# A change to a kernel

A Trainium2 kernel in raw Bass. Each change is traced through the code before it is run; then its result is given, and at the end why.

## The inputs

From the reference program:

~~~python
D_MODEL = 1024
BATCH = 1
SEQ = 512
DEPTH = 2
N_EVEN = (DEPTH + 1) // 2
N_ODD = DEPTH // 2
MLA_HEADS = 8
MLA_Q_RANK = 384
MLA_KV_RANK = 256
MLA_NOPE = 64
MLA_ROPE = 32
MLA_V = 64
MLA_QK = MLA_NOPE + MLA_ROPE
Q_BLOCK = 128
RET_HEADS = 8
RET_DK = 64
RET_DV = 64
RET_CHUNK = 128
RET_DECAY_BASE = 5.0
GLA_HEADS = 4
GLA_DK = 128
GLA_DV = 256
GLA_GATE_RANK = 16
GLA_TAU = 16.0
GLA_CHUNK = 64
D_FF = 2816
CONV_W = 3
ROPE_THETA = 10000.0
EPS = 1e-6
EVEN_SPLIT = (MLA_Q_RANK, MLA_KV_RANK, MLA_ROPE,
              RET_HEADS * RET_DK, RET_HEADS * RET_DK, RET_HEADS * RET_DV, RET_HEADS * RET_DV)
EVEN_IN = MLA_Q_RANK + MLA_KV_RANK + MLA_ROPE + 2 * RET_HEADS * RET_DK + 2 * RET_HEADS * RET_DV
EVEN_OUT = MLA_HEADS * MLA_V + RET_HEADS * RET_DV
ODD_SPLIT = (GLA_HEADS * GLA_DK, GLA_HEADS * GLA_DK, GLA_HEADS * GLA_DV, GLA_HEADS * GLA_DV,
             GLA_GATE_RANK, GLA_GATE_RANK)
ODD_OUT = GLA_HEADS * GLA_DV
D_MIX = D_MODEL
FOX_HEADS = 8
N_GROUPS = 4
def setup_inputs(seed=0):
    out = dict(first_inputs(seed))
    for name, value in second_inputs(seed + 1).items():
        if name != "x":
            out[name + "_2"] = value
    return out
def setup_inputs(seed=0):
    import zlib
    import numpy as np
    out = dict(_drawn_inputs(seed))
    spreads = {}
    factors = {'mla_q_norm': 8.0,
     'mla_kv_norm': 8.0,
     'mla_q_head_norm': 8.0,
     'mla_k_head_norm': 8.0,
     'ret_out_norm': 13.175,
     'gla_b_gate_fwd': 2.996,
     'gla_b_gate_bwd': 3.142,
     'gla_out_norm': 12.255,
     'ffn_conv_b': 2.75,
     's5_a_re_2': 64.0,
     's5_a_im_2': 31.928,
     's5_log_dt_2': 36.304,
     's5_b_re_2': 45.888,
     's5_b_im_2': 49.872,
     's5_c_re_2': 48.296,
     's5_c_im_2': 51.496,
     's5_b_glu_2': 200.0,
     'mlstm_conv_b_2': 48.455,
     'mlstm_i_bias_2': 64.0,
     'moe_b_group_2': 27.109,
     'moe_b_expert_2': 27.149,
     'ffn_norm': 4.205}
    for name, (base, spread) in spreads.items():
        noise = np.random.default_rng([zlib.crc32(name.encode()), seed]).standard_normal(out[name].shape)
        drawn = base * np.exp(spread * noise) if base else spread * noise
        out[name] = jnp.asarray(drawn.astype(out[name].dtype))
    for name, factor in factors.items():
        out[name] = (out[name] * factor).astype(out[name].dtype)
    return out
~~~

## The kernel

This version passes the check below. Parts that the changes do not touch are left out, as marked.

~~~python
from contextlib import ExitStack
import numpy as np
import concourse.bass as bass
from concourse import mybir
ALU = mybir.AluOpType
ACT = mybir.ActivationFunctionType
F32 = mybir.dt.float32
F16 = mybir.dt.float16
U32 = mybir.dt.uint32
I32 = mybir.dt.int32
AX = mybir.AxisListType.X
S = 512
D = 1024
KT = 8
FF = 22
# ... lines 16 to 23 left out
ALPHA = 4.0 ** 0.25
# ... lines 25 to 40 left out
for _name, _w in (
    ("ident", 128), ("nident", 128), ("ones", 128), ("bd64", 128), ("rot64", 128), ("rot96", 128),
    ("maskn", 128), ("maskt", 128), ("mf", 128), ("mb", 128), ("causal", 128),
    ("oh", 64),
):
    CST[_name] = (_n, _w)
    _n += _w
NCST = _n
# ... lines 49 to 61 stand in the diff
        self.hi, self.lo, self.ready, self.inv, self.t_inv = hi, lo, ready, inv, t_inv
class Queues:
    def __init__(self, sem):
        self.make = sem
        self.q = {k: [] for k in ("pe", "act", "dve", "pool", "sp")}
        self.waited = {k: {} for k in self.q}
        self.last = {k: None for k in self.q}
        self.stage = 0
        self.fresh()
    def fresh(self):
        self.sem = {k: self.make(f"s_{k}{self.stage}") for k in ("pe", "act", "dve", "pool")}
        self.count = {k: 0 for k in self.sem}
        self.stage += 1
    def put(self, k, fn, after, sig=True):
        waits = []
        if k in ("act", "dve", "pool"):
            after = [*after, self.last[k]]
        for t in after:
            if t is None:
                continue
            if isinstance(t[0], tuple):
                self.put_waits(k, t, waits)
                continue
            s, v = t
            if self.waited[k].get(id(s), 0) < v:
                self.waited[k][id(s)] = v
                waits = [w for w in waits if w[0] is not s] + [t]
        tok = None
        if sig:
            self.count[k] += 1
            tok = (self.sem[k], self.count[k])
            self.last[k] = tok
        self.q[k].append((waits, fn, (tok[0], 1) if sig else None))
        return tok
    def put_waits(self, k, pair, waits):
        for s, v in pair:
            if self.waited[k].get(id(s), 0) < v:
                self.waited[k][id(s)] = v
                waits.append((s, v))
    def dma(self, k, out, in_, sem, value, after=()):
        waits = []
        for t in after:
            if t is not None and self.waited[k].get(id(t[0]), 0) < t[1]:
# ... lines 105 to 110 stand in the diff
    def run(self, k, e):
        for waits, fn, inc in self.q[k]:
            for s, v in waits:
                e.wait_ge(s, v)
            if fn is not None:
                ins = fn(e)
                if inc is not None:
                    ins.then_inc(*inc)
    def tt(self, out, a, b, op, *after, eng="dve"):
        return self.put(eng, lambda e: e.tensor_tensor(out, a, b, op), after)
    def ts(self, out, a, s1, s2, op0, op1, *after, eng="dve"):
        if s2 is None:
            return self.put(eng, lambda e: e.tensor_scalar(out, a, s1, None, op0), after)
        return self.put(eng, lambda e: e.tensor_scalar(out, a, s1, s2, op0, op1), after)
    def stt(self, out, a, s, b, op0, op1, *after):
        return self.put("dve", lambda e: e.scalar_tensor_tensor(out, a, s, b, op0, op1), after)
    def scan(self, out, d0, d1, init, op0, op1, *after):
        return self.put("dve", lambda e: e.tensor_tensor_scan(out, d0, d1, init, op0, op1), after)
    def rmax(self, out, a, *after):
        return self.put("dve", lambda e: e.tensor_reduce(out, a, AX, ALU.max), after)
    def rsum(self, out, a, *after):
        return self.put("dve", lambda e: e.tensor_reduce(out, a, AX, ALU.add), after)
    def recip(self, out, a, *after):
        return self.put("dve", lambda e: e.reciprocal(out, a), after)
    def cp(self, out, a, *after, eng="dve"):
        return self.put(eng, lambda e: e.tensor_copy(out, a), after)
    def cpred(self, out, mask, a, *after):
        return self.put("dve", lambda e: e.copy_predicated(out, mask, a), after)
    def memset(self, out, v, *after, eng="pool"):
        return self.put(eng, lambda e: e.memset(out, v), after)
    def act(self, out, a, f, *after, scale=1.0, bias=0.0, total=None):
        if total is not None:
            return self.put("act", lambda e: e.activation(out, a, f, bias=bias, scale=scale, accum_out=total), after)
        return self.put("act", lambda e: e.activation(out, a, f, bias=bias, scale=scale), after)
    def over_partitions(self, out, a, *after):
        return self.put("pool", lambda e: e.partition_all_reduce(out, a, 128, bass.bass_isa.ReduceOp.add), after)
    def mm(self, out, lhsT, rhs, start, stop, *after, sig=False, loose=False):
        return self.put("pe", lambda e: e.matmul(out, lhsT, rhs, start=start, stop=stop,
                                                 skip_group_check=loose), after, sig)
    def tr(self, out, a, ident, *after, sig=False):
        return self.put("pe", lambda e: e.transpose(out, a, ident), after, sig)
    def group(self, out, pairs, *after, start=True, stop=True, loose=False, each=None):
        t = None
        for i, (w, r) in enumerate(pairs):
            last = i == len(pairs) - 1
            own = after if i == 0 else ()
            if each is not None:
                own = (*own, each[i])
            t = self.mm(out, w, r, start and i == 0, stop and last, *own, sig=last, loose=loose)
        return t
class Build:
    def __init__(self, nc, ins, out):
        self.nc, self.ins, self.out = nc, ins, out
        self.ctx = ExitStack()
    def sb(self, name, shape, dt=F32):
        return self.ctx.enter_context(self.nc.sbuf_tensor(name, shape, dt))
    def sem(self, name):
        return self.ctx.enter_context(self.nc.semaphore(name))
    def col(self, name, i=0, p0=0, p1=128, n=1):
        a = COL[name][0] + i
        return self.cols[p0:p1, a:a + n]
    def cst(self, name, p=128, a=0, n=None):
        c, w = CST[name]
        n = w if n is None else n
        return self.csts[0:p, c + a:c + a + n]
    def setup(self, phases):
        nc = self.nc
        self.X = self.sb("X", [128, KT, S])
        self.T = self.sb("T", [128, NT, S])
        self.WK = self.T
        self.H = self.T[:, 42:50, :]
        self.AS = self.sb("AS", [128, 2 * KT, S], F16)
        self.raw = self.sb("raw", [128, 2, SLOT])
        self.WS = self.sb("WS", [128, 2, 2, SLOT], F16)
        self.junk = self.sb("junk", [128, 1024], F16)
        self.cols = self.sb("cols", [128, NCOL])
        self.csts = self.sb("csts", [128, NCST])
        self.small = self.sb("small", [128, 320])
        self.sc = self.sb("sc", [128, 96])
        self.PB = [self.ctx.enter_context(nc.psum_tensor(f"PB{i}", [128, S], F32)) for i in range(8)]
# ... lines 191 to 196 stand in the diff
        self.t_x = p.dma("sp", self.X[:, :, :], self.ins["xT"].rearrange("(t p) s -> p t s", p=128), s0[0], 16)
        self.t_csts = p.dma("sp", self.csts[:, :], self.ins["csts"], s0[1], 16)
        self.fr = [()] * 8
        for k in ("pe", "act", "dve", "pool"):
            p.wait_all(k, [self.t_csts, self.t_cols, self.t_x])
# ... lines 202 to 209 left out
        self.at = 0
# ... lines 211 to 223 left out
        self.t_gain = self.scale_of(self.sc[:, 56:63], 10, self.sc[:, 64:71], self.sc[:, 72:79], self.sc[:, 80:87], t)
# ... lines 225 to 227 left out
        ti, si = tmp.bitcast(I32), s.bitcast(I32)
# ... lines 229 to 234 left out
    def load_chunk(self, i):
# ... lines 236 to 240 left out
        self.raw_tok[i] = self.p.dma("sp", out, src, self.raw_sem[i % 2], 16 * (i // 2 + 1), self.raw_free.get(i - 2, ()))
# ... lines 242 to 247 left out
        st, ar, tot, s, inv, tmp = (self.sc[:, c + a:c + b] for a, b in ((0, 4), (4, 8), (8, 9), (9, 10), (10, 11), (11, 12)))
        raw = [self.raw[:, j, n * q:n * q + n] for q in range(4)]
        hi = [self.WS[:, j, 0, n * q:n * q + n] for q in range(4)]
        lo = [self.WS[:, j, 1, n * q:n * q + n] for q in range(4)]
# ... lines 252 to 267 left out
        for _ in range(n):
# ... lines 269 to 281 left out
        sc = self.sc[:, c:c + 1]
# ... lines 283 to 291 left out
    def side(self, name, out, *after):
        self.n_side += 1
        return self.p.dma("pool", out, self.ins[name], self.sem(f"dv{self.n_side}"), 16, after)
    def flat(self, t0, t1, n, p=128):
        return self.T[0:p, t0:t1, :].rearrange("p a b -> p (a b)")[:, 0:n]
    def barrier(self):
        p = self.p
        now = [p.last[k] for k in ("pe", "act", "dve", "pool") if p.last[k] is not None]
        for k in ("pe", "act", "dve", "pool"):
            p.wait_all(k, now)
        p.fresh()
        self.fr = [()] * 8
    def rstd(self, out, bank, n, eps, rows, *after):
        p = self.p
        t = p.act(out, bank, ACT.Ln, *after, scale=1.0 / n, bias=eps)
        return p.act(out, out, ACT.Exp, t, scale=-0.5)
# ... lines 308 to 317 left out
        self.fr[bank] = (t,)
# ... lines 319 to 326 left out
        s, inv = self.sc[:, 64 + which:65 + which], self.sc[:, 72 + which:73 + which]
        hi = [self.AS[:, i, :] for i in range(KT)]
        lo = [self.AS[:, KT + i, :] for i in range(KT)]
        ready = []
        read = [(), ()]
# ... lines 332 to 342 left out
        small = self.small
# ... lines 344 to 347 left out
        p, small, sc = self.p, self.small, self.sc
# ... lines 349 to 352 left out
    def parts(self, tiles, ready, log2n=19):
        p = self.p
        s, inv, t = self.operand_scale(tiles, log2n, ready)
        hi = [self.AS[:, i, :] for i in range(KT)]
        lo = [self.AS[:, KT + i, :] for i in range(KT)]
        got = []
# ... lines 359 to 362 left out
    def parts_in_place(self, first, n, log2n, t):
        p = self.p
        s, inv, t = self.scale_from(n, log2n, t)
        hi, lo, got = [], [], []
        for i in range(first, first + n):
            v = self.T[:, i - 1, :].bitcast(F16)
            hi.append(v[:, 0:S])
            lo.append(v[:, S:2 * S])
            b = p.act(hi[-1], self.T[:, i, :], ACT.Identity, t, *got[-1:], scale=s)
            got.append(p.stt(lo[-1], self.T[:, i, :], s, hi[-1], ALU.mult, ALU.subtract, b))
        return Split(hi, lo, got, inv, t)
    def layernorm(self, row):
        p, X, PB = self.p, self.X, self.PB
        tmp = [self.WK[:, 36 + i, :] for i in range(4)]
        now = p.last["dve"]
        m = p.group(PB[0][:, :], [(self.cst("ones"), X[:, i, :]) for i in range(KT)], now, *self.fr[0])
        mu = p.act(tmp[3], PB[0][:, :], ACT.Copy, m, scale=1.0 / D)
        self.fr[0] = (mu,)
        used = [(), ()]
        for i in range(KT):
            c = p.tt(X[:, i, :], X[:, i, :], tmp[3], ALU.subtract, mu)
            t = p.act(tmp[i % 2], X[:, i, :], ACT.Square, c, *used[i % 2])
            m = p.mm(PB[1][:, :], self.cst("ones"), tmp[i % 2], i == 0, i == KT - 1, t,
                     *(self.fr[1] if i == 0 else ()), sig=True)
# ... lines 387 to 404 stand in the diff
        n = 0
        for t0 in range(first, first + n_tiles, per):
            t1 = min(t0 + per, first + n_tiles)
            i, wh, wl, sc, t_sc = self.chunk(name, t0, t1, kt, act)
            extra = begin(t0, t1, sc, t_sc) if begin else None
            t_w = self.part_tok[i]
# ... lines 411 to 446 left out
    def add_out(self, name, act, kt=KT, banks=(4, 5, 6, 7)):
        p, X = self.p, self.X
        def use(t, b, m, sc, extra):
            return (p.stt(X[:, t, :], self.PB[b][:, :], sc, X[:, t, :], ALU.mult, ALU.add, m),)
        self.project(name, 0, 8, kt, act, banks, use)
    def grow(self, *after):
        for i in range(KT):
            t = self.p.ts(self.X[:, i, :], self.X[:, i, :], ALPHA, None, ALU.mult, None, *after, eng="pool")
        return t
# ... lines 456 to 473 left out
    def given(self):
        return self.parts([self.X[:, i, :] for i in range(KT)], [None] * KT)
    def even0(self):
        p, X, H, WK, PB = self.p, self.X, self.H, self.WK, self.PB
# ... lines 478 to 488 left out
        tp = p.dma("sp", posi, self.ins["posb"], self.sem("dpos"), 16)
# ... lines 490 to 495 left out
            def use(i, b, m, sc, extra):
                j = i % 4
                raw = raw_tile[i % 2]
                c = p.act(raw, PB[b][:, :], ACT.Identity, m, *roped.get(i % 2, ()), scale=sc)
                rb = 6 + i % 2
                r = p.mm(PB[rb][:, :], self.cst("rot64"), raw, True, True, c, *self.fr[rb], sig=True)
                a = p.tt(dst[j], raw, c64, ALU.mult, c, t_rope)
                s = p.tt(tmp[4], PB[rb][:, :], s64, ALU.mult, r)
                self.fr[rb] = (s,)
                roped[i % 2] = (a, r)
                p.tt(dst[j], dst[j], tmp[4], ALU.add, a, s)
                return (c,)
# ... lines 508 to 520 left out
        wide = self.AS[:, :, :].rearrange("p a b -> p (a b)").bitcast(F32)
# ... lines 522 to 530 left out
        p, H, PB, sm = self.p, self.H, self.PB, self.small
# ... lines 532 to 540 left out
        t_lg = p.tt(lg, lg, e, ALU.subtract, t, a)
        R = w[0][:, :]
        flat = self.WK[:, 22:24, :].rearrange("p a b -> p (a b)")[:, 0:896]
# ... lines 544 to 551 left out
        st = [w[i] for i in range(8, 12)]
        sq, r, nrm = w[12], w[13], w[14]
        read = [(), ()]
# ... lines 555 to 585 left out
        p, H, WK, PB, sm = self.p, self.H, self.WK, self.PB, self.small
# ... lines 587 to 592 left out
        sq, rs, qn, tr, raw, rc = (WK[:, i, :] for i in range(22, 28))
        mcol = [sm[:, 64:68], sm[:, 68:72]]
        t_one = [p.memset(kT[i][96:97, :], 1.0) for i in range(2)][-1]
# ... lines 596 to 604 left out
        t_v = t
        scale = 96.0 ** -0.5
# ... lines 607 to 609 left out
        side = [()]
# ... lines 611 to 632 left out
        ready = make(0)
# ... lines 634 to 665 left out
        p, WK, PB = self.p, self.WK, self.PB
        act = self.normed(f"ffn{layer}", 2 * layer + 1, [WK[:, 36 + i, :] for i in range(3)])
        hid = [WK[:, 1 + i, :] for i in range(FF)]
        cv = [WK[:, 24 + i, :] for i in range(3)]
        tap = [self.small[:, 6 * i:6 * i + 6].rearrange("p (j t) -> p j t", j=3) for i in range(2)]
        done, sums = [], []
# ... lines 672 to 677 left out
        def use(t, b, m, sc, extra):
            i = t // 2
            ps = PB[b]
            if t % 2 == 0:
                c = cv[i % 3]
                w = [extra[0][:, j, i % 2:i % 2 + 1] for j in range(3)]
                a = p.act(c, ps[:, :], ACT.Identity, m, extra[1], *(done[i - 3:i - 2] if i >= 3 else ()), scale=w[1],
                          bias=self.col(f"cb{layer}", i))
                a = p.stt(c[:, 1:S], ps[:, 0:S - 1], w[0], c[:, 1:S], ALU.mult, ALU.add, a)
                a = p.stt(c[:, 0:S - 1], ps[:, 1:S], w[2], c[:, 0:S - 1], ALU.mult, ALU.add, a)
                gate[i] = p.act(c, c, ACT.Silu, a)
                return (a,)
            d = p.stt(hid[i], ps[:, :], sc, cv[i % 3], ALU.mult, ALU.mult, m, gate[i])
            done.append(d)
            sums.append(p.act(self.junk[:, 0:S], hid[i], ACT.Square, d, total=self.small[:, 256 + i:257 + i]))
            return (d,)
# ... lines 694 to 697 left out
        p, X, H, WK, PB, sm = self.p, self.X, self.H, self.WK, self.PB, self.small
# ... lines 699 to 705 left out
        sc = 128.0 ** -0.5
# ... lines 707 to 721 left out
        wide = self.AS[:, :, :].rearrange("p a b -> p (a b)").bitcast(F32)[0:32, 0:1024]
        tw = self.side("w_gate", wide)
        wg = wide.rearrange("p (d n) -> p d n", d=2)
        T = [WK[:, i, :] for i in range(25, 42)]
        at = T[0:2]
# ... lines 727 to 847 left out
    def even1(self):
        p, X, H, WK, PB, sm = self.p, self.X, self.H, self.WK, self.PB, self.small
        xs = [X[:, i, :] for i in range(KT)]
# ... lines 851 to 855 left out
        t1, t2, one = WK[0:8, 21, :], WK[0:8, 22, :], WK[0:8, 23, :]
        t_v1 = p.memset(vaug, 1.0)
        t_one = p.memset(one, 1.0)
        wf = self.flat(33, 34, 64).rearrange("p (k e) -> p k e", k=8)
        tw = self.side("w_fox_f", self.flat(33, 34, 64))
# ... lines 861 to 877 left out
        self.fr[4] = (t,)
        t = self.log_sigmoid(c, c, t1, t2, (t,))
        t = p.scan(t1, one, c, 0.0, ALU.mult, ALU.add, t, t_one)
        cum = t1
        self.barrier()
        self.fox(fq, fk, vaug, cum)
        self.barrier()
# ... lines 885 to 893 stand in the diff
        kT = [WK[:, 26, :], WK[:, 27, :]]
        pT = [WK[:, i, :] for i in range(28, 32)]
        rc = WK[:, 32, :]
        fsel = self.flat(33, 35, 1024, 8)
        t_fs = self.side("foxsel", fsel)
        mcol = [sm[:, 64:68], sm[:, 68:72]]
        for i in range(2):
# ... lines 901 to 903 left out
            t_one = p.memset(kT[i][64:65, :], 1.0)
        used = [(), ()]
        pt_read = [()] * 4
        def make(h):
            r0 = 64 * (h % 2)
            j = h % 2
            cb = 6 + j
            a = p.act(qT[j][0:64, :], fq[h // 2][r0:r0 + 64, :], ACT.Copy, *used[j])
            b = p.cp(kT[j][0:64, :], fk[h // 2][r0:r0 + 64, :], *used[j])
            m = p.mm(PB[cb][:, :], fsel[:, 128 * h:128 * h + 128], cum, True, False, t_fs, *self.fr[cb], sig=True,
                     loose=True)
# ... lines 915 to 917 left out
        ready = make(0)
# ... lines 919 to 953 left out
    def s5(self, u):
        p, H, WK, PB, sm = self.p, self.H, self.WK, self.PB, self.small
# ... lines 956 to 961 left out
        (dt, mag, th, k, r, cs, sn, nre, nim, den, zr, zi, f, t1) = (
            sm[:, 16 * i:16 * i + 16] for i in range(14))
        are, aim = self.col("a_re", n=16), self.col("a_im", n=16)
        M, A, SB = ALU.mult, ALU.add, ALU.subtract
# ... lines 966 to 995 left out
        bbr, bbi, tx, bbrT, bbiT, T = (WK[:, i, :] for i in range(0, 6))
# ... lines 997 to 1003 left out
        for b, src, dst, t in ((0, bbr, bbrT, t_r), (1, bbi, bbiT, t_i)):
# ... lines 1005 to 1013 left out
        co, si, wr, wi, x1, x2, ph = W2[0]
        ph2 = WK[:, 21, :]
        hr = [WK[:, 22, :], WK[:, 24, :]]
        hi = [WK[:, 23, :], WK[:, 25, :]]
        ys = [WK[:, i, :] for i in range(26, 30)]
        read = [(), ()]
        for st in range(16):
# ... lines 1021 to 1058 left out
        act = self.parts(ys, ty, 18)
        def use(i, b, m, s_, extra):
            a = p.act(x1 if i % 2 else x2, PB[b][:, :], ACT.Sigmoid, m, p.last["dve"], scale=s_,
                      bias=self.col("b_glu", i))
# ... lines 1063 to 1094 stand in the diff
        def softmax(src):
            mx, ex, sn = tile(4), tile(4, 4), tile(4)
            p.rmax(mx, src)
            t = p.tt(ex, src, wide(mx), SB)
# ... lines 1099 to 1114 left out
        gv, goh = top(gp)
        pick, el = tile(4, 4), tile(4, 4)
        for g in range(4):
            dst = el if g == 0 else pick
            p.tt(dst, lg[:, :, 4 + 4 * g:8 + 4 * g], wide(goh[:, :, g]), M)
            if g:
                p.tt(el, el, pick, A)
        ep = softmax(el)
        v1, oh1 = top(ep)
# ... lines 1124 to 1171 stand in the diff
        M, A, SB, MX = ALU.mult, ALU.add, ALU.subtract, ALU.max
        qk = [WK[:, i, :] for i in range(16)]
        vv = WK[:, 16:24, :].rearrange("p (q a) b -> p q (a b)", q=4)
        og = [WK[:, i, :] for i in range(24, 32)]
        wg = self.flat(41, 42, 512).rearrange("p (k e) -> p k e", k=8)
        tw = self.side("w_mgate", self.flat(41, 42, 512))
# ... lines 1178 to 1183 left out
        def conv(i, b, m, sc, extra):
            ps, c = PB[b], qk[i]
# ... lines 1186 to 1200 left out
        one = WK[0:8, 40, :]
        t_one = p.memset(one, 1.0)
        t_i = p.ts(ig, PB[4][0:8, :], self.col("ib", 0, 0, 8), None, A, None, m)
        t = p.act(z, PB[4][32:40, :], ACT.Identity, m, bias=self.col("fb", 0, 32, 40))
        self.fr[4] = (t, t_i)
# ... lines 1206 to 1217 left out
        sel = self.flat(40, 42, 1024, 8)
        t_sel = self.side("sel8", sel)
# ... lines 1220 to 1222 left out
        sc = 128.0 ** -0.5
# ... lines 1224 to 1250 left out
        den = WK[0:8, 37, :]
        t = p.act(den, PB[5][0:8, :], ACT.Abs, m)
        p.tt(den, den, en, MX, t, t_en)
        t = p.recip(den, den)
        for h in range(8):
            mb = 6 + h % 2
            m = p.mm(PB[mb][:, :], sel[:, 128 * h:128 * h + 128], den, True, True, t, *self.fr[mb], sig=True)
            x = p.tt(H[:, h, :], H[:, h, :], PB[mb][:, :], M, m)
# ... lines 1259 to 1267 stand in the diff
        now = [p.last[k] for k in ("pe", "act", "dve", "pool") if p.last[k] is not None]
        s = self.sem("dout")
        t = p.dma("sp", self.out.rearrange("(t p) s -> p t s", p=128), self.X[:, :, :], s, 16, now)
        p.wait_all("sp", [t])
        with self.nc.Block() as block:
            @block.sync
            def _(e):
                p.run("sp", e)
            @block.tensor
            def _(e):
                p.run("pe", e)
            @block.scalar
            def _(e):
                p.run("act", e)
            @block.vector
            def _(e):
                p.run("dve", e)
            @block.gpsimd
            def _(e):
                p.run("pool", e)
def build(nc, ins, out, phases=Build.PHASES):
# ... lines 1289 to 1295 stand in the diff
            elif name == "even0":
                b.even0()
# ... lines 1298 to 1308 stand in the diff
    nt = -(-n // 128)
    out = np.zeros((k, nt * 128), w.dtype)
    out[:, :n] = w
    out = out.reshape(k // 128, 128, nt, 128).transpose(2, 1, 0, 3)
    return np.ascontiguousarray(out if order is None else out[order])
def pair_up(a, b):
    ta, tb = tiles_of(a), tiles_of(b)
    return np.ascontiguousarray(np.stack([ta, tb], 1).reshape(-1, *ta.shape[1:]))
# ... lines 1317 to 1319 left out
def constants():
    c = np.zeros((128, NCST), np.float32)
    def at(name):
# ... lines 1323 to 1329 left out
    for name, lo, hi, size, half in (("rot64", 0, 128, 64, 32), ("rot96", 64, 96, 32, 16)):
# ... lines 1331 to 1339 left out
    at("mf")[:] = same & (i[:, None] <= i[None])
    at("mb")[:] = same & (i[:, None] > i[None])
    at("causal")[:] = i[:, None] <= i[None]
    for h in range(8):
# ... lines 1344 to 1354 stand in the diff
def layout(**a):
    f32 = np.float32
    a = {k: np.asarray(v) for k, v in a.items()}
    out = {}
# ... lines 1359 to 1366 stand in the diff
        n = -(-v.size // 128)
        full = np.zeros(n * 128, f32)
        full[:v.size] = v
        c = COL[name][0] + i
        cols[:, c:c + n] = full.reshape(n, 128).T
# ... lines 1372 to 1423 left out
    out["w_gate"] = g.reshape(32, -1)
    out["w_out_odd"] = tiles_of(a["w_out_odd"][0])
    for l in range(2):
        up = a["ffn_w_up"][l]
        out[f"w_up{l}"] = pair_up(up[:, :2816], up[:, 2816:])
# ... lines 1429 to 1437 stand in the diff
    for name, v in (("s5_br", a["s5_b_re_2"][0]), ("s5_bi", a["s5_b_im_2"][0])):
        m = np.zeros((16, 2, 64, 2, 16), f32)
        for g2 in range(2):
            m[:, g2, :, g2, :] = v[g2::2]
        out[name] = np.ascontiguousarray(m.transpose(1, 2, 0, 3, 4)).reshape(128, -1)
    for name, v in (("s5_cr", a["s5_c_re_2"][0]), ("s5_ci", a["s5_c_im_2"][0])):
        m = np.zeros((2, 64, 16, 128), f32)
        for st in range(16):
# ... lines 1446 to 1449 left out
    out["w_glu"] = tiles_of(a["s5_w_glu_2"][0])
    out["w_out_even_2"] = tiles_of(a["even_w_out_2"][0])
    w = a["odd_w_in_2"][0]
    out["w_in_odd_2"] = tiles_of(w[:, :4096])
# ... lines 1454 to 1457 left out
    out["w_out_odd_2"] = tiles_of(a["odd_w_out_2"][0])
# ... lines 1459 to 1464 left out
    ins = {k: nc.dram_tensor(f"in_{k}", v.shape, mybir.dt.from_np(v.dtype), kind="ExternalInput").ap()
           for k, v in arrays.items()}
# ... lines 1467 to 1470 left out
~~~

## The check

Each version is built for the chip and then run in the instruction-level simulator with its race detector on. The run must end, and the outputs must be finite and agree with the reference within bounds. A version can fail by a data race, a semaphore race, a deadlock, NaN or inf, wrong values, a read of memory that it has not written, or a refusal by the build. The simulator fills memory that was never written with NaN and refuses most reads of bytes that still belong to an earlier tile. The race detector takes semaphore waits and drains, with what follows from them, as order. Queue order serves between TensorE's matmuls and transposes, except in the row-tile case below; on another engine it does not order a compute instruction's write after an earlier compute instruction's read, whatever the distance. It also counts as data races, when nothing orders them, two engines on one PSUM bank and 32-partition quadrant, reads included; two matmuls from different row tiles of one tiling mode into one bank and quadrant; and two Pool instructions in which different Q7 cores both read or both write the same 16 partitions, the cores being counted from each operand's start partition. A wait on an engine's compute instruction covers its earlier compute instructions. Most reads of SBUF or PSUM bytes last written under another tensor's name are refused, padding included.

## Change 1, to the kernel above

~~~diff
--- before.py
+++ after.py
@@ -49,13 +49,12 @@
 WEIGHTS = (
     ("w_in_even", 22, 8), ("w_out_even", 8, 8), ("w_up0", 44, 8), ("w_down0", 8, 22),
     ("w_in_odd", 25, 8), ("w_out_odd", 8, 8), ("w_up1", 44, 8), ("w_down1", 8, 22),
-    ("w_in_even_2", 16, 8), ("w_glu", 4, 4), ("w_out_even_2", 8, 8), ("moe_up0", 64, 8), ("moe_down0", 8, 32),
-    ("w_in_odd_2", 32, 8), ("w_out_odd_2", 8, 8), ("moe_up1", 64, 8), ("moe_down1", 8, 32),
+    ("w_in_even_2", 16, 8), ("w_glu", 4, 4), ("w_out_even_2", 8, 8), ("w_in_odd_2", 32, 8), ("w_out_odd_2", 8, 8),
 )
 PHASE_OF = {
     "even0": ("w_in_even", "w_out_even"), "ffn0": ("w_up0", "w_down0"), "odd0": ("w_in_odd", "w_out_odd"),
     "ffn1": ("w_up1", "w_down1"), "even1": ("w_in_even_2", "w_glu", "w_out_even_2"),
-    "moe0": ("moe_up0", "moe_down0"), "odd1": ("w_in_odd_2", "w_out_odd_2"), "moe1": ("moe_up1", "moe_down1"),
+    "moe0": (), "odd1": ("w_in_odd_2", "w_out_odd_2"), "moe1": (),
 }
 class Split:
     def __init__(self, hi, lo, ready, inv, t_inv):
@@ -105,6 +104,15 @@
                 self.waited[k][id(t[0])] = t[1]
                 waits.append(t)
         self.q[k].append((waits, lambda e: e.dma_start(out, in_), (sem, 16)))
+        return (sem, value)
+    def gather(self, out, table, rows, sem, value, *after):
+        waits = []
+        for t in after:
+            if t is not None and self.waited["pool"].get(id(t[0]), 0) < t[1]:
+                self.waited["pool"][id(t[0])] = t[1]
+                waits.append(t)
+        at = bass.IndirectOffsetOnAxis(rows, 0)
+        self.q["pool"].append((waits, lambda e: e.indirect_dma_start(out, None, table, at), (sem, 16)))
         return (sem, value)
     def wait_all(self, k, after):
         self.q[k].append((list(after), None, None))
@@ -191,6 +199,7 @@
         self.p = Queues(self.sem)
         self.raw_sem = [self.sem(f"dw{i}") for i in range(2)]
         self.n_side = 0
+        self.named = {}
         s0 = [self.sem(f"di{i}") for i in range(3)]
         p = self.p
         self.t_cols = p.dma("sp", self.cols[:, :], self.ins["cols"], s0[2], 16)
@@ -387,18 +396,10 @@
             used[i % 2] = (m,)
         t = self.rstd(tmp[2], PB[1][:, :], D, self.col("eps5"), 128, m)
         self.fr[1] = (t,)
-        s, inv = self.sc[:, 68 + row:69 + row], self.sc[:, 76 + row:77 + row]
-        hi = [self.AS[:, i, :] for i in range(KT)]
-        lo = [self.AS[:, KT + i, :] for i in range(KT)]
-        got = []
         for i in range(KT):
             c = p.stt(X[:, i, :], X[:, i, :], self.col("lng", 8 * row + i), tmp[2], ALU.mult, ALU.mult, t)
-            a = p.act(X[:, i, :], X[:, i, :], ACT.Identity, c, bias=self.col("lnb", 8 * row + i))
-            if row < 3:
-                a = p.act(hi[i], X[:, i, :], ACT.Identity, a, self.t_gain, scale=s)
-                got.append(p.stt(lo[i], X[:, i, :], s, hi[i], ALU.mult, ALU.subtract, a))
+            p.act(X[:, i, :], X[:, i, :], ACT.Identity, c, bias=self.col("lnb", 8 * row + i))
         self.barrier()
-        return Split(hi, lo, got, inv, self.t_gain) if row < 3 else None
     def project(self, name, first, n_tiles, kt, act, banks, use, begin=None):
         p = self.p
         per = min(4, SLOT // (kt * 128))
@@ -885,9 +886,11 @@
         self.s5(u)
         self.barrier()
         self.grow()
+        weights = self.moe_weights(0)
         self.add_out("w_out_even_2", self.parts([H[:, i, :] for i in range(KT)], [None] * KT))
         self.barrier()
-        return self.layernorm(0)
+        self.layernorm(0)
+        return weights
     def fox(self, fq, fk, vaug, cum):
         p, H, WK, PB, sm = self.p, self.H, self.WK, self.PB, self.small
         qT = [WK[:, 24, :], WK[:, 25, :]]
@@ -1063,32 +1066,85 @@
             p.tt(H[:, 4 + i, :], ys[i], x1 if i % 2 else x2, M, a)
             return (a,)
         self.project("w_glu", 0, 4, 4, act, (0, 1, 2, 3), use)
-    def moe(self, layer, act):
-        p, X, H, WK, PB, sm = self.p, self.X, self.H, self.WK, self.PB, self.small
+    def turn_of(self, name):
+        sem, n = self.named.get(name) or (self.sem(name), 0)
+        self.named[name] = (sem, n + 16)
+        return sem, n + 16
+    def moe_weights(self, layer):
+        p = self.p
+        gu = [self.flat(8 * i, 8 * i + 8, 4096) for i in range(3)]
+        dn = [self.flat(24 + 4 * i, 28 + 4 * i, 2048) for i in range(3)]
+        t_gu, t_dn = {}, {}
+        now = [p.last[k] for k in ("pe", "act", "dve", "pool")]
+        for b in range(3):
+            t_gu[b] = p.dma("sp", gu[b], self.ins[f"moe_up{layer}"][128 * b:128 * b + 128, :], *self.turn_of(f"u{b}"), now)
+            t_dn[b] = p.dma("sp", dn[b], self.ins[f"moe_down{layer}"][128 * b:128 * b + 128, :], *self.turn_of(f"d{b}"), now)
+        return gu, dn, t_gu, t_dn
+    def moe(self, layer, weights=None):
+        p, X, T, PB, sm = self.p, self.X, self.T, self.PB, self.small
+        NE, NB = 16, 23
+        nc = self.nc
+        gu, dn, t_gu, t_dn = weights or self.moe_weights(layer)
         xs = [X[:, i, :] for i in range(KT)]
-        M, A, SB = ALU.mult, ALU.add, ALU.subtract
-        wr = self.flat(41, 42, 160).rearrange("p (k e) -> p k e", k=8)
-        tw = self.side(f"w_route{layer}", self.flat(41, 42, 160))
-        sel = self.flat(42, 46, 2048, 16)
-        t_sel = self.side("sel", sel)
+        M, A, SB, MX = ALU.mult, ALU.add, ALU.subtract, ALU.max
+        rows_d = nc.dram_tensor(f"moe_x{layer}", (S, D), F32, kind="Internal").ap()
+        out_d = nc.dram_tensor(f"moe_y{layer}", (NB * 128, D), F32, kind="Internal").ap()
+        xg = [self.flat(36 + 2 * i, 38 + 2 * i, 1024) for i in range(2)]
+        xT = [self.flat(40 + 2 * i, 42 + 2 * i, 1024) for i in range(2)]
+        hid = [T[:, 44, 256 * i:256 * i + 256] for i in range(2)]
+        sl = [T[:, 45, 256 * i:256 * i + 256] for i in range(2)]
+        hT = [T[:, 46, 256 * i:256 * i + 256] for i in range(2)]
+        wr = T[:, 47, 0:160].rearrange("p (k e) -> p k e", k=8)
+        slot = T[:, 48, :]
+        xrow = self.AS[:, :, :].rearrange("p a b -> p (a b)").bitcast(F32).rearrange("p (q d) -> p q d", q=4)
+        xflat = X[:, :, :].rearrange("p a b -> p (a b)")
+        onehot = xflat[:, 0:2048].bitcast(F16).rearrange("p (k s) -> p k s", k=8)
+        yst = [xflat[:, 2048 + 1024 * i:3072 + 1024 * i] for i in range(2)]
+        tw = self.side(f"w_route{layer}", T[:, 47, 0:160])
         for q in range(4):
             m = p.group(PB[7][:, 20 * q:20 * q + 20],
                         [(xs[k][:, 128 * q:128 * q + 128], wr[:, k, :]) for k in range(KT)], tw,
                         *(self.fr[7] if q == 0 else ()))
-        t_grown = self.grow(m, *act.ready)
-        off = [0]
-        def tile(*shape):
+        t_lg = m
+        t_row = []
+        for q in range(4):
+            got = []
+            for half in range(2):
+                b = 2 * (q % 2) + half
+                for i in range(4):
+                    m = p.tr(PB[b][:, 128 * i:128 * i + 128], xs[4 * half + i][:, 128 * q:128 * q + 128], self.cst("ident"),
+                             *(self.fr[b] if i == 0 else ()), sig=i == 3)
+                t = p.act(xrow[:, q, 512 * half:512 * half + 512], PB[b][:, :], ACT.Copy, m)
+                self.fr[b] = (t,)
+                got.append(t)
+            t_row.append(p.dma("sp", rows_d[128 * q:128 * q + 128, :], xrow[:, q, :],
+                               *self.turn_of(f"r{q}"), got))
+        x_read = m
+        off = [0, 0]
+        def tile(*shape, wide=False):
             n = int(np.prod(shape))
-            a = sm[:, off[0]:off[0] + n]
-            off[0] += n
+            a = (T[:, 49, :] if wide else sm)[:, off[wide]:off[wide] + n]
+            off[wide] += n
             if len(shape) == 2:
                 return a.rearrange("p (a b) -> p a b", a=shape[0])
             if len(shape) == 3:
                 return a.rearrange("p (a b c) -> p a b c", a=shape[0], b=shape[1])
             return a
+        ni = tile(64, wide=True)
+        nint = ni.bitcast(I32)
+        si = sl[0].bitcast(I32)
+        t = p.put("pool", lambda e: e.iota(slot.bitcast(I32), [[1, S]], base=0, channel_multiplier=0), ())
+        t_slot = p.cp(slot, slot.bitcast(I32), t, eng="pool")
+        t = p.put("pool", lambda e: e.iota(nint[:, 0:NE], [[1, NE]], base=0, channel_multiplier=0), ())
+        t = p.put("pool", lambda e: e.iota(nint[:, 32:36], [[128, 4]], base=0, channel_multiplier=1), ())
+        num, tok = ni[:, 0:NE], ni[:, 32:36]
+        t = p.cp(num, nint[:, 0:NE], eng="pool")
+        t = p.cp(tok, nint[:, 32:36], eng="pool")
+        tok16 = tile(2, wide=True).bitcast(F16)
+        t_num = p.cp(tok16, tok, eng="pool")
         lg = tile(4, 20)
         t = p.tt(lg, PB[7][:, 0:80].rearrange("p (a b) -> p a b", a=4),
-                 self.col(f"mb{layer}", n=20).unsqueeze(1).to_broadcast([128, 4, 20]), A, m)
+                 self.col(f"mb{layer}", n=20).unsqueeze(1).to_broadcast([128, 4, 20]), A, t_lg)
         self.fr[7] = (t,)
         def wide(a, n=4):
             return a.unsqueeze(2).to_broadcast([128, 4, n])
@@ -1124,48 +1180,206 @@
         rest = tile(4, 4)
         p.stt(rest, oh1, -2.0, ep, M, A)
         v2, oh2 = top(rest)
+        one = [tile(4, 4, 4, wide=True) for _ in range(2)]
+        both = tile(4, 16, wide=True)
+        for a, oh in zip(one, (oh1, oh2)):
+            for g in range(4):
+                t = p.tt(a[:, :, g, :], oh, wide(goh[:, :, g]), M)
+        pairs = [a.rearrange("p q g e -> p q (g e)") for a in one]
+        t = p.tt(both, pairs[0], pairs[1], A, t)
+        r3 = lambda a: a.rearrange("p (q e) -> p q e", q=4)
+        flat = both.rearrange("p q e -> p (q e)")
+        upto, all_ = PB[6][:, 0:64], PB[6][:, 64:80]
+        p.mm(upto, self.cst("causal"), flat, True, False, t, *self.fr[6], loose=True)
+        for q in range(3):
+            for r in range(q + 1, 4):
+                p.mm(upto[:, 16 * r:16 * r + 16], self.cst("ones"), both[:, q, :], False, q == 2, loose=True)
+        for q in range(4):
+            m = p.mm(all_, self.cst("ones"), both[:, q, :], q == 0, q == 3, loose=True, sig=q == 3)
         den = tile(4)
         p.tt(den, v1, v2, A)
         p.recip(den, den)
         p.tt(den, den, gv, M)
         p.tt(v1, v1, den, M)
-        p.tt(v2, v2, den, M)
-        p.tt(oh1, oh1, wide(v1), M)
-        p.tt(oh2, oh2, wide(v2), M)
-        p.tt(oh1, oh1, oh2, A)
-        cb = tile(4, 4, 4)
-        for g in range(4):
-            t = p.tt(cb[:, :, g, :], oh1, wide(goh[:, :, g]), M)
-        cbT = WK[0:16, 36, :]
+        t_v = p.tt(v2, v2, den, M)
+        more, end, far, one16 = (tile(16, wide=True) for _ in range(4))
+        p.memset(one16, 1.0, eng="dve")
+        p.ts(end, all_, -1.0, 0.0, A, MX, m)
+        p.cp(far.bitcast(I32), end)
+        p.ts(end.bitcast(I32), far.bitcast(I32), 7, None, ALU.logical_shift_right, None)
+        p.cp(more, end.bitcast(I32))
+        p.scan(end, one16, more, 0.0, M, A)
+        p.tt(far, end, more, SB)
+        p.tt(far, far, num, SB, t_num)
+        p.ts(far, far, float(NE - 1), 128.0, A, M)
+        p.ts(one16, num, 128.0, -1.0, M, A)
+        at, over = tile(4, 16, wide=True), tile(4, 16, wide=True)
+        q16 = lambda a: a.unsqueeze(1).to_broadcast([128, 4, 16])
+        p.ts(over, r3(upto), 128.5, None, ALU.is_gt, None)
+        p.tt(over, over, q16(far), M)
+        t = p.tt(at, r3(upto), q16(one16), A)
+        self.fr[6] = (t,)
+        p.tt(at, at, over, A)
+        pos, rel = tile(2, 4, wide=True), tile(8, wide=True)
+        for a, ps in zip(pairs, (pos[:, 0, :], pos[:, 1, :])):
+            p.tt(a, a, at, M)
+            p.rsum(ps, a)
+        pos = pos.rearrange("p k q -> p (k q)")
+        pos_i, w_i, x_i = (sm[:, o:o + n].bitcast(U32) for o, n in ((256, 8), (264, NB - NE), (288, NB)))
+        t_pos = p.cp(pos_i, pos)
+        w_f = tile(NB - NE, wide=True)
+        cmp_ = T[:, 47, 192:192 + 16 * (NB - NE)].rearrange("p (b e) -> p b e", b=NB - NE)
+        for b in range(NB - NE):
+            p.ts(cmp_[:, b, :], end, float(b), None, ALU.is_le, None)
+        p.rsum(w_f, cmp_)
+        p.ts(w_f, w_f, 15.0, 128.0, ALU.min, M)
+        p.ts(w_f, w_f, tok[:, 0:1], None, A, None)
+        t_w = p.cp(w_i, w_f)
+        one_read, t_ids, t_one = [x_read], {}, {}
+        def match(r, k0, k1):
+            for k in range(k0, k1):
+                if k == 0:
+                    p.ts(rel, pos, float(512 * r), None, SB, None)
+                t_one[r] = p.ts(onehot[:, k, :], slot, rel[:, k:k + 1], None, ALU.is_equal, None, t_slot, *one_read)
+        def ids(r):
+            n = min(4, NB - 4 * r)
+            for b in range(4 * r, 4 * r + n):
+                c = 128 * (b - 4 * r)
+                for k in range(8):
+                    m = p.mm(PB[7][:, b:b + 1], onehot[:, k, c:c + 128], tok16[:, k % 4:k % 4 + 1], k == 0, k == 7,
+                             t_one[r], t_num, *self.fr[7], loose=True, sig=k == 7)
+            one_read[0] = m
+            t_ids[r] = p.cp(x_i[:, 4 * r:4 * r + n], PB[7][:, 4 * r:4 * r + n], m)
+        t_x, gu_read, dn_read, xg_read, y_done = {}, {}, {}, {}, {}
+        def load(b, to, table, name, read):
+            if b < NE:
+                return p.dma("sp", to[b % 3], self.ins[table][128 * b:128 * b + 128, :], *self.turn_of(f"{name}{b % 3}"),
+                             [read[b - 3]])
+            return p.gather(to[b % 3], self.ins[table], w_i[:, b - NE:b - NE + 1], *self.turn_of(f"more_{name}{b % 3}"),
+                            t_w, read[b - 3])
+        def load_gu(b):
+            if b < NB:
+                t_gu[b] = load(b, gu, f"moe_up{layer}", "u", gu_read)
+        def load_dn(b):
+            if b < NB:
+                t_dn[b] = load(b, dn, f"moe_down{layer}", "d", dn_read)
+        def load_x(b):
+            if b < NB:
+                t_x[b] = p.gather(xg[b % 2], rows_d, x_i[:, b:b + 1], *self.turn_of(f"x{b % 2}"), t_ids[b // 4],
+                                  xg_read.get(b - 2), *t_row)
+        xT_tok, xT_read, hid_tok, h_read, hT_tok, hT_read, sl_tok = {}, {}, {}, {}, {}, {}, {}
+        def turn(b):
+            got = []
+            for half in range(2):
+                for i in range(4):
+                    m = p.tr(PB[half][:, 128 * i:128 * i + 128], xg[b % 2][:, 512 * half + 128 * i:512 * half + 128 * i + 128],
+                             self.cst("ident"), t_x[b], *(self.fr[half] if i == 0 else ()), sig=i == 3)
+                dst = xT[b % 2][:, 512 * half:512 * half + 512]
+                t = (p.act(dst, PB[0][:, :], ACT.Copy, m, xT_read.get(b - 2)) if half == 0
+                     else p.cp(dst, PB[1][:, :], m, xT_read.get(b - 2)))
+                self.fr[half] = (t,)
+                got.append(t)
+            xg_read[b] = m
+            xT_tok[b] = tuple(got)
+        def up(b):
+            bank = 2 + b % 2
+            m = p.group(PB[bank][:, :], [(xT[b % 2][:, 128 * k:128 * k + 128], gu[b % 3][:, 512 * k:512 * k + 512])
+                                         for k in range(KT)], t_gu[b], xT_tok[b], *self.fr[bank])
+            gu_read[b] = xT_read[b] = m
+            s = p.act(sl[b % 2], PB[bank][:, 0:256], ACT.Silu, m, hid_tok.get(b - 2))
+            hid_tok[b] = p.tt(hid[b % 2], sl[b % 2], PB[bank][:, 256:512], M, s, m, h_read.get(b - 2))
+            self.fr[bank] = (hid_tok[b],)
+        def turn_hid(b):
+            for c in range(2):
+                m = p.tr(PB[4][:, 128 * c:128 * c + 128], hid[b % 2][:, 128 * c:128 * c + 128], self.cst("ident"),
+                         hid_tok[b], *(self.fr[4] if c == 0 else ()), sig=c == 1)
+            h_read[b] = m
+            hT_tok[b] = p.cp(hT[b % 2], PB[4][:, 0:256], m, hT_read.get(b - 2))
+            self.fr[4] = (hT_tok[b],)
+        def down(b):
+            got = []
+            for half in range(2):
+                bank = 5 + half
+                m = p.group(PB[bank][:, :], [(hT[b % 2][:, 128 * c:128 * c + 128],
+                                              dn[b % 3][:, 1024 * c + 512 * half:1024 * c + 512 * half + 512])
+                                             for c in range(2)], hT_tok[b], t_dn[b], *self.fr[bank])
+                dst = yst[b % 2][:, 512 * half:512 * half + 512]
+                t = (p.act(dst, PB[bank][:, :], ACT.Copy, m, x_read, y_done.get(b - 2)) if half == 0
+                     else p.cp(dst, PB[bank][:, :], m, x_read, y_done.get(b - 2)))
+                self.fr[bank] = (t,)
+                got.append(t)
+            hT_read[b] = dn_read[b] = m
+            y_done[b] = p.dma("sp", out_d[128 * b:128 * b + 128, :], yst[b % 2], *self.turn_of(f"y{b % 2}"), got)
+        match(0, 0, 8)
+        ids(0)
+        for b in range(2):
+            load_x(b)
+        turn(0)
+        for b in range(NB):
+            up(b)
+            load_gu(b + 3)
+            r = (b + 2) // 4
+            if b % 4 == 2 and 4 * r < NB:
+                ids(r)
+            if b + 1 < NB:
+                turn(b + 1)
+            if b + 2 < NB:
+                load_x(b + 2)
+            if b > 0:
+                down(b - 1)
+                load_dn(b + 2)
+            turn_hid(b)
+            if b < 2:
+                match(1, 4 * b, 4 * b + 4)
+            elif 4 * (r + 1) < NB:
+                k = 2 * ((b + 2) % 4)
+                match(r + 1, k, k + 2)
+        down(NB - 1)
+        y = [self.flat(2 * i, 2 * i + 2, 1024) for i in range(8)]
+        z = [self.flat(16 + 2 * q, 18 + 2 * q, 1024) for q in range(4)]
+        st = [sm[:, 312 + i:313 + i] for i in range(4)]
+        junk = self.flat(24, 26, 1024)
+        row = 2 * layer + 1
+        lastm = p.last["pe"]
+        first, sums = {}, []
         for q in range(4):
-            m = p.tr(PB[6][0:16, 128 * q:128 * q + 128], cb[:, q, :, :].rearrange("p a b -> p (a b)"),
-                     self.cst("ident"), t, *self.fr[6], sig=q == 3)
-        t_cb = p.cp(cbT, PB[6][0:16, :], m)
-        self.fr[6] = (t_cb,)
-        hid = [WK[:, 1 + i, :] for i in range(32)]
-        sl = [WK[:, 33 + i, :] for i in range(3)]
-        hold = {}
-        done = []
-        sums = []
-        def use(t, b, m, sc, extra):
-            e, f, n = t // 4, (t % 4) // 2, t // 2
-            if t % 2 == 0:
-                hold["s"] = p.act(sl[n % 3], PB[b][:, :], ACT.Silu, m, *(done[n - 3:n - 2] if n >= 3 else ()), scale=sc)
-                return (hold["s"],)
-            if f == 0:
-                cbk = 6 + e % 2
-                hold["c"] = p.mm(PB[cbk][:, :], sel[:, 128 * e:128 * e + 128], cbT, True, True, t_cb, t_sel,
-                                 *self.fr[cbk], sig=True)
-            x = p.stt(sl[n % 3], PB[b][:, :], sc, sl[n % 3], M, M, m, hold["s"])
-            d = p.tt(hid[n], sl[n % 3], PB[6 + e % 2][:, :], M, x, hold["c"])
-            self.fr[6 + e % 2] = (d,)
-            done.append(d)
-            sums.append(p.act(self.junk[:, 0:S], hid[n], ACT.Square, d, total=self.small[:, 256 + n:257 + n]))
-            return (x,)
-        self.project(f"moe_up{layer}", 0, 64, KT, act, (0, 1, 2, 3), use)
-        self.add_out(f"moe_down{layer}", self.parts_in_place(1, 32, 21, sums[-1]), 32, (4, 5))
+            for k in range(2):
+                n = 2 * q + k
+                first[n] = p.gather(y[n], out_d, pos_i[:, 4 * k + q:4 * k + q + 1], *self.turn_of(f"g{n}"), t_pos, lastm,
+                                    y_done[NB - 1], y_done[NB - 2])
+        mu, var, rs, neg = (sm[:, o:o + 4] for o in (80, 84, 88, 92))
+        def weigh(q):
+            a, c = y[2 * q], y[2 * q + 1]
+            t = p.act(a, a, ACT.Identity, first[2 * q], t_v, scale=v1[:, q:q + 1])
+            t = p.stt(a, c, v2[:, q:q + 1], a, M, A, first[2 * q + 1], t)
+            sums.append(p.stt(z[q], xrow[:, q, :], ALPHA, a, M, A, t))
+        weigh(0)
+        for q in range(4):
+            if q < 3:
+                weigh(q + 1)
+            t = p.act(junk, z[q], ACT.Identity, sums[q], total=mu[:, q:q + 1])
+            t = p.act(neg[:, q:q + 1], mu[:, q:q + 1], ACT.Copy, t, scale=-1.0 / D)
+            t = p.act(junk, z[q], ACT.Square, t, bias=neg[:, q:q + 1], total=var[:, q:q + 1])
+            t = self.rstd(rs[:, q:q + 1], var[:, q:q + 1], D, self.col("eps5"), 128, t)
+            t = p.ts(z[q], z[q], neg[:, q:q + 1], rs[:, q:q + 1], A, M, t)
+            for i in range(KT):
+                m = p.tr(PB[i][:, 128 * q:128 * q + 128], z[q][:, 128 * i:128 * i + 128], self.cst("ident"), t,
+                         *(self.fr[i] if q == 0 else ()), sig=q == 3)
+                if q == 3:
+                    self.fr[i] = (m,)
+        s, inv = self.sc[:, 68 + row:69 + row], self.sc[:, 76 + row:77 + row]
+        hi = [self.AS[:, i, :] for i in range(KT)]
+        lo = [self.AS[:, KT + i, :] for i in range(KT)]
+        got = []
+        for i in range(KT):
+            t = p.act(X[:, i, :], PB[i][:, :], ACT.Identity, *self.fr[i], y_done[NB - 1], y_done[NB - 2],
+                      scale=self.col("lng", 8 * row + i), bias=self.col("lnb", 8 * row + i))
+            self.fr[i] = (t,)
+            if row < 3:
+                a = p.act(hi[i], X[:, i, :], ACT.Identity, t, self.t_gain, scale=s)
+                got.append(p.stt(lo[i], X[:, i, :], s, hi[i], M, SB, a))
         self.barrier()
-        return self.layernorm(2 * layer + 1)
+        return Split(hi, lo, got, inv, self.t_gain) if row < 3 else None
     def odd1(self, act):
         p, X, H, WK, PB, sm = self.p, self.X, self.H, self.WK, self.PB, self.small
         xs = [X[:, i, :] for i in range(KT)]
@@ -1259,9 +1473,11 @@
             self.fr[mb] = (x,)
             p.tt(H[:, h, :], H[:, h, :], og[h], M, x)
         self.barrier()
+        weights = self.moe_weights(1)
         self.add_out("w_out_odd_2", self.parts([H[:, i, :] for i in range(KT)], [None] * KT))
         self.barrier()
-        return self.layernorm(2)
+        self.layernorm(2)
+        return weights
     PHASES = ("even0", "ffn0", "odd0", "ffn1", "even1", "moe0", "odd1", "moe1")
     def finish(self):
         p = self.p
@@ -1289,7 +1505,7 @@
     b = Build(nc, ins, out)
     with b.ctx:
         b.setup(phases)
-        act = None
+        act = weights = None
         for name in phases:
             if name in ("ffn0", "ffn1"):
                 b.ffn(int(name[3]))
@@ -1298,11 +1514,12 @@
             elif name == "odd0":
                 b.odd0()
             elif name == "even1":
-                act = b.even1()
+                weights = b.even1()
             elif name == "odd1":
-                act = b.odd1(act or b.given())
+                weights = b.odd1(act or b.given())
             else:
-                act = b.moe(int(name[3]), act or b.given())
+                act = b.moe(int(name[3]), weights)
+                weights = None
         b.finish()
 def tiles_of(w, order=None):
     k, n = w.shape
@@ -1344,11 +1561,10 @@
         at("oh")[:, 8 * h + h] = 1
     return c
 def selectors():
-    sel = np.zeros((16, 16 * 128), np.float32)
+    sel = np.zeros((8, 8 * 128), np.float32)
     fox = np.zeros((8, 8 * 128), np.float32)
-    for e in range(16):
-        sel[e, 128 * e:128 * e + 128] = 1
     for h in range(8):
+        sel[h, 128 * h:128 * h + 128] = 1
         fox[h, 128 * h + 64] = 1
         fox[h, 128 * h + 96] = -1
     return sel, fox
@@ -1359,8 +1575,7 @@
     out["xT"] = np.ascontiguousarray(a["x"][0].T)
     out["posb"] = np.ascontiguousarray(np.broadcast_to(a["positions"].reshape(1, S), (128, S)))
     out["csts"] = constants()
-    out["sel"], out["foxsel"] = selectors()
-    out["sel8"] = np.ascontiguousarray(out["sel"][0:8, 0:1024])
+    out["sel8"], out["foxsel"] = selectors()
     cols = np.zeros((128, NCOL), f32)
     def put(name, v, i=0):
         v = np.asarray(v).reshape(-1)
@@ -1429,9 +1644,10 @@
         out[f"w_down{l}"] = tiles_of(a["ffn_w_down"][l])
         wr = np.concatenate([a["moe_w_group_2"][l], a["moe_w_expert_2"][l].transpose(1, 0, 2).reshape(D, 16)], 1)
         out[f"w_route{l}"] = rows_of(wr).reshape(128, -1)
-        flat = lambda v: v.transpose(1, 0, 2).reshape(D, 16 * 256)
-        out[f"moe_up{l}"] = pair_up(flat(a["moe_w_gate_2"][l]), flat(a["moe_w_up_2"][l]))
-        out[f"moe_down{l}"] = tiles_of(a["moe_w_down_2"][l].reshape(16 * 256, D))
+        up = np.concatenate([a["moe_w_gate_2"][l], a["moe_w_up_2"][l]], 2).reshape(16, 8, 128, 512)
+        out[f"moe_up{l}"] = np.ascontiguousarray(up.transpose(0, 2, 1, 3)).reshape(16 * 128, 4096)
+        down = a["moe_w_down_2"][l].reshape(16, 2, 128, 1024)
+        out[f"moe_down{l}"] = np.ascontiguousarray(down.transpose(0, 2, 1, 3)).reshape(16 * 128, 2048)
     w = a["even_w_in_2"][0]
     out["w_in_even_2"] = tiles_of(np.concatenate([w[:, 0:1536], w[:, 1544:2056]], 1))
     out["w_fox_f"] = rows_of(w[:, 1536:1544]).reshape(128, -1)
~~~

### Trace

1. Hunks in order.
- `WEIGHTS`/`PHASE_OF`: the four moe weights leave the chunk stream.
- `gather`: an indirect DMA on the Pool queue with its own semaphore.
- `named`: a table of reusable semaphores.
- `layernorm`: no longer writes AS and returns nothing.
- `even1`/`odd1`: `moe_weights` loads T tiles 0..35 before `add_out`.
- `moe`: dense experts become 23 blocks of 128 slots, using T 0..49, X, AS, `small`, all eight banks, two DRAM tensors, and semaphores u, d, r, more_, x, y, g.
- `build`, `selectors`, `layout`: wiring, an 8-row `sel8`, and row layouts `moe_up` [2048,4096] and `moe_down` [2048,2048].

2. Early weight loads. Does anything still use T 0..35? `now` holds the last tokens of four engines, taken just after a barrier, and the SP DMA waits on them. What follows is `parts` over H (T 42..49), AS, raw, X, and `layernorm` with `36 + i`. The printed lines show no use of tiles 0..35; lines inside `operand_scale` and `chunk` are left out. Sizes: `flat(8*i, 8*i+8, 4096)` is 8·512, `flat(24+4*i, 28+4*i, 2048)` is 4·512, and both match the DRAM rows.

3. Logits and row copies. Bank 7 columns 0..79 get four sequential groups, and the DVE add waits `t_lg`. Row transposes use banks 0,1 for q=0, 2,3 for q=1, then 0,1 again after `*(self.fr[b] if i == 0 else ())`. `xrow` is AS as [4,1024] fp32, which is 8192 fp16 elements. The `r{q}` DMA waits both ACT copies. X is next written by `onehot` and `yst`; these wait `x_read`, the last transpose, and earlier TensorE reads complete before it in program order.

4. Do the small tiles overlap? Wide tiles in T 49: 64+2+128+64+64+128+8+8+7 = 473 of 512. In `sm`, the old `cb` of 64 columns came right after `den` within 320, so the tiles up to `den` end by 256. `pos_i` 256..263, `w_i` 264..270 and `x_i` 288..310 therefore clear them. Later `mu, var, rs, neg` take 80..95. `lg` ends at 80, and softmax temporaries are allocated before `v1` and `v2`; `top` is unprinted. The writes come after `sums`, a late DVE token, so only dead temporaries appear exposed.

5. Counting in bank 6. `causal` gives inclusive counts over 64 columns with start; the `ones` products add onto set bits. `all_` then starts at column 64. Does its start spoil `upto`? The Trainium skill's PSUM page says a first matmul clears the bank's bits and not its data, and no further accumulation enters `upto`. So the counts survive. DVE waits `m`.

6. Slot arithmetic. `more` = max(n−1,0) shifted right by 7. At most 1024 pairs exist, so the sum of floors is at most 7 and NB−NE=7 suffices. With `far`=128·(start−e+15), an overflowing token gets upto−1+128(start+15): for upto=129, start=0 that is 2048, the first row of block 16. For upto=128 the row is 128e+127. In `w_f`, counting `end <= b` names the expert, clipped to 15, times 128 plus the partition. All values are exact. The shift's output and the copy to `more` go through I32 views of the same tensor, and every DVE instruction waits the preceding one.

7. `match`/`ids`. For r=0, `match(0,0,8)` then `ids(0)`: lhsT is onehot [128 tokens, 128 slots], rhs a token-number column. fp16 holds 0..511 exactly. `fr[7]` is not refreshed, so can `ids(1)` write bank 7 while DVE still copies `t_ids[0]`? `ids(1)` waits `t_one[1]`, issued on DVE after `t_ids[0]`, and `put` chains DVE on its last token; closed. Schedule: b=0,1 do match(1) k 0..7; b=2 does ids(1) and match(2) k 0,1; b=3,4,5 finish it; b=6 does ids(2). Last: b=14..17 match(5), b=18 ids(5) with n=3. Rewriting onehot waits `one_read[0]`. `load_x(4)` comes at b=2 after ids(1), and `load_x(20)` at b=18 after ids(5).

8. Block pipeline. b=0: up in bank 2, `load_gu(3)` after `gu_read[0]`, `turn(1)`, `load_x(2)` after `xg_read[0]`, `turn_hid(0)` in bank 4. b=1: bank 3, then `down(0)` in 5 and 6, `load_dn(3)` after `dn_read[0]`. b=13: `load_gu(16)` becomes a Pool gather waiting `t_w` and `gu_read[13]`. b=22: all loads return, then `down(22)`. In `up`, ACT reads the bank first and DVE waits `s`, so no two-engine bank use. `sl`, `hid`, `hT`, `xT` and `yst` each wait their b−2 reader. Bank 6 starts after `fr[6]`, the `at` token, later than the `over` and `all_` reads. Every wait points to something earlier in program order, so no cycle forms.

9. Semaphore reuse. u0 reaches 32 only after PE, having waited 16, frees the slot; x and y likewise through `xg_read` and `y_done.get(b-2)`. `more_u` and `u` are separate, keeping SP and Pool increments apart. Across layers `barrier` stands between for Pool's, and SP waits on `now` or `got`. The kernel's total number of semaphores cannot be formed with lines left out; 28 names are added.

10. Combining. Gathers wait `t_pos`, `lastm` and both last `y_done`; each earlier y DMA was waited on before its slot was rewritten, so all 2944 rows are in DRAM. They write T 0..15 after every PE read of the weights. z (16..23) and `junk` (24..25) follow through `first`, so dead weights only. Then `v1` and `v2` scale, and z = ALPHA·xrow plus the sum, replacing `grow`. `neg` is the negative mean, the Square uses it as bias, `rs` follows.

11. Return to X. Transposes put z[q] at `PB[i][:, 128*q...]`. Bank 7 with its old `fr[7]` is covered by `t`, a DVE token after every `t_ids`. The X writes wait both y semaphores, so `yst` is fully read. AS is overwritten after transposes of z[3], hence after every `xrow` read. `Split` goes to `odd1`; row 3 returns None.

12. Layout. up [16,8,128,512] transposed gives [e,p,k,512], matching `gu[..][:, 512*k...]`, gate then up. down gives [f,c,1024], matching `1024*c`. `sel8` holds the same values as before.

13. Operands. Pool touches only SBUF and DRAM. DVE instructions take at most one PSUM tensor input. Iota, copies and matmul operands start at partition 0. `slot`, `num`, `tok` are written before their reads via `t_slot` and `t_num`.

14. Weighing. No fault stands. The riskiest access is `ids` rewriting bank 7 without refreshing `fr[7]`, closed by the wait on `t_one[r]`. Remaining doubt lies in unprinted lines, the semaphore total, and builder acceptance of the indirect DMA. A pass is forecast.

Verdict before the run: it passes the check (chance of passing: 77 in 100).

### Result

The version passed the check.

## Why change 1 passed

A near version failed with a data race:

~~~text
RaceCondition: Single-core race (core 0)
WRITE(T) without proper synchronization with prior op READ(T) which is DVE instruction #1863, but this WRITE is only synchronized with DVE instructions through #1862. The current op is SDMA packets on HWDGE queue of SP (qSPDynamicHW) engines 0,1,2,3,4,5,6,7,8,9,10,11,12,13,14,15 (#69 on engine 0).
Prior Instruction I-20120 : DVE TensorTensor wait:S[s_dve11]>=332 out=[dt.float32@T_set+24576:[[25600, 128], [1, 512]]] in=[dt.float32@T_set+14336:[[25600, 128], [1, 512]], dt.float32@T_set+5632:[[25600, 128], [1, 512]]] op=AluOpType.mult  update:S[s_dve11]++1
[cut]
~~~

From that version to this one:

~~~diff
--- before.py
+++ after.py
@@ -1076,7 +1076,8 @@
         dn = [self.flat(24 + 4 * i, 28 + 4 * i, 2048) for i in range(3)]
         t_gu, t_dn = {}, {}
+        now = [p.last[k] for k in ("pe", "act", "dve", "pool")]
         for b in range(3):
-            t_gu[b] = p.dma("sp", gu[b], self.ins[f"moe_up{layer}"][128 * b:128 * b + 128, :], *self.turn_of(f"u{b}"))
-            t_dn[b] = p.dma("sp", dn[b], self.ins[f"moe_down{layer}"][128 * b:128 * b + 128, :], *self.turn_of(f"d{b}"))
+            t_gu[b] = p.dma("sp", gu[b], self.ins[f"moe_up{layer}"][128 * b:128 * b + 128, :], *self.turn_of(f"u{b}"), now)
+            t_dn[b] = p.dma("sp", dn[b], self.ins[f"moe_down{layer}"][128 * b:128 * b + 128, :], *self.turn_of(f"d{b}"), now)
         return gu, dn, t_gu, t_dn
     def moe(self, layer, weights=None):
~~~

The easiest place to break is the weight prefetch. `barrier` calls `wait_all` only for `("pe", "act", "dve", "pool")`, so the SP queue passes it freely. `moe_weights` writes T tiles 0..35 from SP while the phase before may still be reading them.

The line that holds is `now = [p.last[k] for k in ("pe", "act", "dve", "pool")]`, passed to every prefetch DMA. It names the last signalled instruction of each engine. The check's rule that a wait on an engine's compute instruction covers its earlier compute instructions then orders all prior reads.

The near version lacks exactly that. Its message shows a DVE multiply writing T+24576 from T+14336 and T+5632. With 512-element tiles these are tiles 48, 28 and 11, which fits `p.tt(H[:, 4 + i, :], ys[i], x1 if i % 2 else x2, M, a)` with i=2, since `ys` begins at tile 26. The SP write was ordered only through DVE #1862, and this read is #1863.

The destination is cut. Likely it is `gu[1]` (tiles 8..15, holding 11), though `dn[1]` (28..31, holding 28) also overlaps. The Trainium skill's overview likewise says engines run in parallel and synchronise only through semaphores.

The trace in hindsight. The forecast was right. Step 2 decided it: it saw that the SP DMA waits on `now`, the real guard, but not that `barrier` leaves SP out. Step 14 ranked the bank 7 rewrite as riskiest; the near run broke at the prefetch instead.

Step 2 is false in "taken just after a barrier" for `even1`: there `self.grow()` stands between, so the Pool token is the last of `grow`. In `odd1` it holds.

The other sums recount: 473 columns, 28 semaphore names, 2944 rows, row 2048.

Steps 2, 4, 9 and 14 rested partly on left-out lines. The pass settles their doubts about tiles 0..35, the semaphore total and builder acceptance of the indirect DMA, for this simulator and build; the chip is not run.

To carry over. When a prefetch is issued from a queue that the kernel's barrier does not cover, check that waits on that queue, at or before each such DMA, order it after the last reader of every tile it overwrites.
